# A change to a kernel

A Trainium2 kernel in Tile. Each change is traced through the code before it is run; then its result is given, and at the end why.

## The inputs

From the reference program:

~~~python
D_MODEL = 1024
BATCH = 1
SEQ = 256
DEPTH = 2
HEAD_DIM = 64
H_MLA = 8
H_MOBA = 8
MLA_WIDTH = H_MLA * HEAD_DIM
MOBA_WIDTH = H_MOBA * HEAD_DIM
D_MIX = MLA_WIDTH + MOBA_WIDTH
Q_LORA = 256
KV_LORA = 128
NOPE_DIM = 64
ROPE_DIM = 32
V_DIM = HEAD_DIM
QK_DIM = NOPE_DIM + ROPE_DIM
ROPE_THETA = 10000.0
MOBA_BLOCK = 256
MOBA_TOPK = 3
Q_BLOCK = 128
MOBA_Q_CHUNK = 64
N_BUCKETS = 32
REL_MAX_DIST = 4096
EPS = 1e-6
IN_SPLITS = (Q_LORA, KV_LORA, ROPE_DIM, MLA_WIDTH, MOBA_WIDTH, MOBA_WIDTH, MOBA_WIDTH, MOBA_WIDTH)
IN_OFFSETS = (Q_LORA,
              Q_LORA + KV_LORA,
              Q_LORA + KV_LORA + ROPE_DIM,
              Q_LORA + KV_LORA + ROPE_DIM + MLA_WIDTH,
              Q_LORA + KV_LORA + ROPE_DIM + MLA_WIDTH + MOBA_WIDTH,
              Q_LORA + KV_LORA + ROPE_DIM + MLA_WIDTH + 2 * MOBA_WIDTH,
              Q_LORA + KV_LORA + ROPE_DIM + MLA_WIDTH + 3 * MOBA_WIDTH)
kernel_name = "hybrid_mla_moba_adaln_block"
def setup_inputs(seed: int = 0) -> dict:
    key = jax.random.key(seed)
    ks = jax.random.split(key, 20)
    f32 = jnp.float32
    nrm = lambda k, shape, s: jax.random.normal(k, shape, f32) * s
    return {
        "x": nrm(ks[0], (BATCH, SEQ, D_MODEL), 1.0),
        "c": nrm(ks[1], (BATCH, D_MODEL), 1.0),
        "positions": jnp.broadcast_to(jnp.arange(SEQ, dtype=jnp.int32), (BATCH, SEQ)),
        "norm_g": 1.0 + nrm(ks[2], (DEPTH, D_MODEL), 0.05),
        "w_ada": nrm(ks[3], (DEPTH, D_MODEL, 3 * D_MODEL), 0.5 * D_MODEL ** -0.5),
        "b_ada": nrm(ks[4], (DEPTH, 3 * D_MODEL), 0.01),
        "w_in": nrm(ks[5], (DEPTH, D_MODEL, D_IN), D_MODEL ** -0.5),
        "mla_q_norm_g": 1.0 + nrm(ks[6], (DEPTH, Q_LORA), 0.05),
        "mla_w_uq": nrm(ks[7], (DEPTH, Q_LORA, H_MLA * QK_DIM), Q_LORA ** -0.5),
        "mla_kv_norm_g": 1.0 + nrm(ks[8], (DEPTH, KV_LORA), 0.05),
        "mla_w_ukv": nrm(ks[9], (DEPTH, KV_LORA, H_MLA * (NOPE_DIM + V_DIM)), KV_LORA ** -0.5),
        "mla_q_g": 1.0 + nrm(ks[10], (DEPTH, QK_DIM), 0.05),
        "mla_k_g": 1.0 + nrm(ks[11], (DEPTH, QK_DIM), 0.05),
        "moba_q_g": 1.0 + nrm(ks[12], (DEPTH, HEAD_DIM), 0.05),
        "moba_k_g": 1.0 + nrm(ks[13], (DEPTH, HEAD_DIM), 0.05),
        "w_out": nrm(ks[14], (DEPTH, D_MIX, D_MODEL), D_MIX ** -0.5),
        "rel_bias": nrm(ks[15], (N_BUCKETS, H_MOBA), 0.5),
    }
def setup_inputs(seed=0):
    import zlib
    import numpy as np
    out = dict(_drawn_inputs(seed))
    spreads = {}
    factors = {'norm_g': 7.515,
     'b_ada': 8.0,
     'mla_q_norm_g': 8.0,
     'mla_kv_norm_g': 8.0,
     'mla_q_g': 8.0,
     'mla_k_g': 8.0,
     'moba_q_g': 8.0,
     'moba_k_g': 8.0,
     'rel_bias': 3.187}
    for name, (base, spread) in spreads.items():
        noise = np.random.default_rng([zlib.crc32(name.encode()), seed]).standard_normal(out[name].shape)
        drawn = base * np.exp(spread * noise) if base else spread * noise
        out[name] = __import__('jax').numpy.asarray(drawn.astype(out[name].dtype))
    for name, factor in factors.items():
        out[name] = (out[name] * factor).astype(out[name].dtype)
    return out
~~~

## The kernel

This version passes the check below. Parts that the changes do not touch are left out, as marked.

~~~python
from contextlib import ExitStack
import numpy as np
import concourse.bass as bass
import concourse.tile as tile
from concourse import mybir
from concourse._compat import with_exitstack
from concourse.masks import make_identity
F32 = mybir.dt.float32
F32R = mybir.dt.float32r
I32 = mybir.dt.int32
AF = mybir.ActivationFunctionType
ALU = mybir.AluOpType
AX = mybir.AxisListType
PSUM = bass.MemoryType.PSUM
S = 256
NT = 2
D = 1024
KT = 8
DEPTH = 2
H = 8
HD = 64
QKD = 96
EPS = 1e-6
NEG = -1e38
# ... lines 25 to 109 stand in the diff
    for bits in (8, 19, 30):
        v = np.floor(rest * 2.0 ** bits) / 2.0 ** bits
        parts.append(float(v))
        rest -= v
    parts.append(float(np.float32(rest)))
    for i in range(2):
        V.tensor_scalar(kk[:, i], angf, float(np.float32(1.0 / two_pi)), 0.25 * i, op0=ALU.mult, op1=ALU.add)
        V.tensor_copy(rr[:, i], angf)
    V.tensor_scalar(kk, kk, MAGIC, MAGIC, op0=ALU.add, op1=ALU.subtract)
    V.tensor_scalar(kh, kk, 1.0 / 4096.0, MAGIC, op0=ALU.mult, op1=ALU.add)
    V.tensor_scalar(kh, kh, MAGIC, 4096.0, op0=ALU.subtract, op1=ALU.mult)
    V.tensor_tensor(kl, kk, kh, op=ALU.subtract)
    for v in parts:
        for k in (kh, kl):
            V.scalar_tensor_tensor(rr, k, -v, rr, op0=ALU.mult, op1=ALU.add)
# ... lines 125 to 183 stand in the diff
    def plan(key, src, c0, n):
        pieces.extend((key, a, src, c0, n) for a in range(KT // 2))
    def emit_pieces(upto):
        while emitted[0] < min(upto, len(pieces)):
            key, a, src, c0, n = pieces[emitted[0]]
            nm = f"{key[0]}{key[1]}_{a}"
            raw = wp.tile([128, 2, 512], F32, tag="raw", bufs=RAW, name=f"raw_{nm}")
            hi = wp.tile([128, 2, 512], F32R, tag="whi", bufs=8, name=f"whi_{nm}")
            lo = wp.tile([128, 2, 512], F32R, tag="wlo", bufs=8, name=f"wlo_{nm}")
            nc.sync.dma_start(raw[:, :, 0:n], src[a * 256:(a + 1) * 256, c0:c0 + n]
# ... lines 194 to 198 left out
    def piece(key, a):
        if (key, a) not in halves:
            emit_pieces(next(i for i, p in enumerate(pieces) if p[:2] == (key, a)) + 1)
        i, hi, lo = halves[key, a]
        emit_pieces(i + 1 + AHEAD)
        return hi, lo
    def mm3(o, xh, xl, wh, wl, start, stop):
        T.matmul(o, lhsT=xh, rhs=wh, start=start, stop=False)
        T.matmul(o, lhsT=xh, rhs=wl, start=False, stop=False)
        T.matmul(o, lhsT=xl, rhs=wh, start=False, stop=stop)
# ... lines 209 to 214 stand in the diff
        plan(("bv", l), w_in[l], C_VB, 512)
        for a in range(KT // 2):
            for i in range(2):
                pieces.append(((f"o{i}", l), a, w_out[l], 512 * i, 512))
    ss = [cp.tile([128, 16], F32, name=f"ss{l}") for l in range(DEPTH)]
    gate = [None, None]
# ... lines 221 to 234 stand in the diff
                                  .rearrange("(k p) n -> p k n", p=128))
                for i in range(4):
                    T.matmul(p_[32 * i:32 * i + 32, 0:256], lhsT=crep[:, 4 * a + i], rhs=st[:, i],
# ... lines 238 to 244 stand in the diff
    def ada_ss(l, w, j):
        acc = wp.tile([128, 512], F32, tag="acc", bufs=2, name=f"acc{l}{j}{w}")
        c0 = w * D + j * 512
        for a in range(4):
            st = wp.tile([128, 2, 512], F32, tag="raw", bufs=RAW, name=f"ada_{l}{j}{w}{a}")
            nc.sync.dma_start(st, w_ada[l, a * 256:(a + 1) * 256, c0:c0 + 512]
                              .rearrange("(k p) n -> p k n", p=128))
            for i in range(2):
                k = 2 * a + i
                if k == 0:
                    V.tensor_scalar(acc, st[:, 0], cs[:, 0:1], None, op0=ALU.mult)
# ... lines 256 to 262 stand in the diff
        ss_finish(l, w, 4 * j, p_, 4)
    def ada_gate(l):
        g_ = cp.tile([128, D], F32, tag="gate", bufs=1, name=f"gate{l}")
        gate[l] = g_
        for j in range(2):
            acc = wp.tile([128, 512], F32, tag="acc", bufs=2, name=f"acg{l}{j}")
            c0 = 2 * D + j * 512
            G.memset(acc, 0.0)
            G.dma_start(acc[0:1], b_ada[l:l + 1, c0:c0 + 512])
            for a in range(4):
                st = wp.tile([128, 2, 512], F32, tag="raw", bufs=RAW, name=f"adag_{l}{j}{a}")
                nc.sync.dma_start(st, w_ada[l, a * 256:(a + 1) * 256, c0:c0 + 512]
                                  .rearrange("(k p) n -> p k n", p=128))
                for i in range(2):
# ... lines 277 to 283 stand in the diff
        main = list(main)
        fill = [list(f) for f in fill]
        done = [0] * len(fill)
        for i, step in enumerate(main):
            step()
            for n, f in enumerate(fill):
                while done[n] < len(f) * (i + 1) / len(main):
                    f[done[n]]()
                    done[n] += 1
    def steps(gen, n):
        return [lambda: next(gen, None)] * n
    h_hi = cp.tile([128, KT, S], F32R, name="h_hi")
    h_lo = cp.tile([128, KT, S], F32R, name="h_lo")
    ga_hi = cp.tile([128, 4, S], F32R, name="ga_hi")
    ga_lo = cp.tile([128, 4, S], F32R, name="ga_lo")
    def g_hi(j, t):
        return (ga_hi if j < 4 else h_hi)[:, j, tok(t)]
# ... lines 301 to 365 stand in the diff
        va = sp.tile([128, NT, H, HD], F32, tag="va", bufs=1, name=f"va{l}")
        cT = sp.tile([128, 3, S], F32, tag="cT", bufs=1, name=f"cT{l}")
        kr = sp.tile([128, NT, 32], F32, tag="kr", bufs=1, name=f"kr{l}")
        krq = sp.tile([128, NT], F32, tag="krq", bufs=1, name=f"krq{l}")
        sg = sp.tile([128, KT, S], F32, tag="sg", bufs=1, name=f"sg{l}")
        uq = []
        for k in range(2):
            u_ = sp.tile([128, 768], F32, tag=("bqT", "bkT")[k], bufs=1, name=f"uq{l}{k}")
            nc.sync.dma_start(u_, mla_w_uq[l, k * 128:(k + 1) * 128])
            uq.append(u_)
        ukv = sp.tile([128, 1024], F32, tag="vb", bufs=1, name=f"ukv{l}")
# ... lines 377 to 399 stand in the diff
                V.tensor_tensor(o.rearrange("p h (o f) -> p h o f", o=2),
                                src[:, :, 16 * half:16 * half + 16].unsqueeze(2).to_broadcast([128, nh, 2, 16]),
                                rope[:, i, l, t, half].rearrange("p (o f) -> p o f", o=2).unsqueeze(1)
                                .to_broadcast([128, nh, 2, 16]), op=ALU.mult)
# ... lines 404 to 410 stand in the diff
                             p_[0:QKD].rearrange("p (h t) -> p h t", h=4), AF.Copy,
                             scale=vec[0:QKD, col:col + 1])
        def mla_q(t):
            qn = sp.tile([128, H, QKD], F32, tag="qn", bufs=2, name=f"qn{l}{t}")
            rp = sp.tile([128, H, 32], F32, tag="rp", bufs=1, name=f"rp{l}{t}")
            sq = sp.tile([128, H, QKD], F32, tag="sq", bufs=1, name=f"sq{l}{t}")
            s8 = sp.tile([128, H], F32, tag="s8", bufs=2, name=f"s8{l}{t}")
# ... lines 418 to 508 stand in the diff
                             rhs=PT[:, hh, b], start=(b == 0), stop=(b == nb - 1))
            gf = oT[:, 0:128]
# ... lines 511 to 589 stand in the diff
    for i in range(384):
        d = 255 - i
        b = 32 if d < 0 else d if d < 16 else 16 + int((d >= edges).sum())
        oh[b, i] = 1.0
    return oh
# ... lines 595 to 600 left out
def kernel(**inputs):
# ... lines 602 to 604 left out
    arrays, args = {}, []
    given = [(n, np.ascontiguousarray(inputs[n])) for n in _INS]
    for name, a in given + [("onehot", _onehot()), ("invf", _INVF)]:
        arrays[f"in_{name}_dram"] = a
        args.append(nc.dram_tensor(f"in_{name}_dram", a.shape, mybir.dt.from_np(a.dtype),
                                   kind="ExternalInput").ap())
    args.append(nc.dram_tensor("out_0_dram", (1, S, D), F32, kind="ExternalOutput").ap())
# ... lines 612 to 615 left out
~~~

## The check

Each version is built for the chip and then run in the instruction-level simulator with its race detector on. The run must end, and the outputs must be finite and agree with the reference within bounds. A version can fail by a data race, a semaphore race, a deadlock, NaN or inf, wrong values, a read of memory that it has not written, or a refusal by the build. The simulator fills memory that was never written with NaN and refuses most reads of bytes that still belong to an earlier tile. Tile gives a tile its slot at its first write; tiles of one tag take their slots in the order in which the code first writes them, while other ready work may be reordered; a deadlock over slots is found when the kernel is built.

## Change 1, to the kernel above

~~~diff
--- before.py
+++ after.py
@@ -25,85 +25,87 @@
 MAGIC = 12582912.0
 PI = 3.1415925
 RAW = 4
-AHEAD = 3
+AHEAD = 4
 C_A, W_A = 0, 416
 C_GA, C_QB, C_KB, C_VB, C_GB = 416, 928, 1440, 1952, 2464
-V_NG, V_B, V_QN, V_KN, V_MQ, V_MK, V_BQ, V_BK, N_V = 0, 16, 48, 52, 54, 56, 58, 60, 62
+V_NG, V_B, N_A = 0, 16, 48
+V_QN, V_KN, V_MQ, V_MK, V_BQ, V_BK, N_B = 0, 4, 6, 8, 10, 12, 14
+EXP_SET = "natural_log_exp_and_others"
 @with_exitstack
 def trunk(ctx, tc, x, c, positions, norm_g, w_ada, b_ada, w_in, mla_q_norm_g, mla_w_uq,
           mla_kv_norm_g, mla_w_ukv, mla_q_g, mla_k_g, moba_q_g, moba_k_g, w_out, rel_bias,
           onehot, invf, out):
     nc = tc.nc
     pool = lambda name, bufs, **kw: ctx.enter_context(tc.tile_pool(name=name, bufs=bufs, **kw))
+    ctx.enter_context(tc.manual_schedule())
     cp = pool("cp", 1)
     wp = pool("wp", 1)
     sp = pool("sp", 1)
     pp = pool("pp", 1, space=PSUM)
     dp = pool("dp", 1, space=bass.MemoryType.DRAM)
     V, A, T, G = nc.vector, nc.scalar, nc.tensor, nc.gpsimd
-    def ps(tag, bufs, name, shape=(128, 512)):
-        return pp.tile(list(shape), F32, tag=tag, bufs=bufs, name=name)
-    mm = lambda name: ps("mm", 4, name)
-    tr = lambda name: ps("tr", 4, name)
-    tmp = wp.tile([128, 1024], F32, tag="raw", bufs=RAW, name="tmp")
-    c8 = tmp[0:8, 0:128]
+    def bank(name):
+        return pp.tile([128, 512], F32, tag="ps", bufs=8, name=name)
+    tmp = sp.tile([128, 1024], F32, tag="sg", bufs=1, name="tmp")
+    c8, rows_a, rows_b = tmp[0:8, 0:128], tmp[0:N_A, 128:256], tmp[0:N_B, 256:384]
+    invf_s, pos_f = tmp[:, 384:400], tmp[:, 400:400 + NT]
+    ang = tmp[:, 416:448].rearrange("p (t f) -> p t f", t=NT)
+    grope = tmp[:, 448:448 + 64 * DEPTH].rearrange("p (i l f) -> p i l f", i=2, l=DEPTH)
+    rr, kk, kh, kl, sc = (tmp[:, 576 + 64 * i:640 + 64 * i].rearrange("p (s f) -> p s f", s=2) for i in range(5))
+    pos_i = cp.tile([128, NT], I32, name="pos_i")
+    xs = cp.tile([128, NT, D], F32, name="xs")
     A.dma_start(c8, c[0].rearrange("(k p) -> k p", p=128))
-    xs = cp.tile([128, NT, D], F32, name="xs")
+    A.dma_start(pos_i, positions[0].rearrange("(t p) -> p t", p=128))
+    A.dma_start(invf_s, bass.AP(tensor=invf.tensor, offset=invf.offset, ap=[[0, 128], [1, 16]]))
+    A.dma_start(rows_a[V_NG:V_NG + 16], norm_g.rearrange("l (k p) -> (l k) p", p=128))
+    for l in range(DEPTH):
+        A.dma_start(rows_a[V_B + 16 * l:V_B + 16 * l + 16], b_ada[l, 0:2 * D].rearrange("(k p) -> k p", p=128))
     for t in range(NT):
         nc.sync.dma_start(xs[:, t], x[0, t * 128:(t + 1) * 128, :])
-    pos_i = cp.tile([128, NT], I32, name="pos_i")
-    G.dma_start(pos_i, positions[0].rearrange("(t p) -> p t", p=128))
-    invf_s = tmp[:, 416:432]
-    G.dma_start(invf_s, bass.AP(tensor=invf.tensor, offset=invf.offset, ap=[[0, 128], [1, 16]]))
     ident = cp.tile([128, 128], F32, name="ident")
     make_identity(nc, ident)
-    ones = cp.tile([128, 128], F32, name="ones")
-    G.memset(ones, 1.0)
-    rows = tmp[0:N_V, 128:256]
-    G.memset(rows, 1.0)
-    A.dma_start(rows[V_NG:V_NG + 16], norm_g.rearrange("l (k p) -> (l k) p", p=128))
-    for l in range(DEPTH):
-        A.dma_start(rows[V_B + 16 * l:V_B + 16 * l + 16],
-                    b_ada[l, 0:2 * D].rearrange("(k p) -> k p", p=128))
-    G.dma_start(rows[V_QN:V_QN + 4], mla_q_norm_g.rearrange("l (k p) -> (l k) p", p=128))
-    G.dma_start(rows[V_KN:V_KN + 2], mla_kv_norm_g)
-    G.dma_start(rows[V_MQ:V_MQ + 2, 0:64], mla_q_g[:, 0:64])
-    G.dma_start(rows[V_MK:V_MK + 2, 0:64], mla_k_g[:, 0:64])
-    for a in (0, 64):
-        G.dma_start(rows[V_BQ:V_BQ + 2, a:a + 64], moba_q_g)
-        G.dma_start(rows[V_BK:V_BK + 2, a:a + 64], moba_k_g)
-    grope = tmp[:, 256:256 + 64 * DEPTH].rearrange("p (i l f) -> p i l f", i=2, l=DEPTH)
+    sel = cp.tile([128, 1], F32, name="sel")
+    G.memset(sel, 0.0)
+    for i in range(4):
+        G.memset(sel[32 * i:32 * i + 1], 1.0)
+    eps_s = cp.tile([128, 1], F32, name="eps_s")
+    G.memset(eps_s, EPS)
+    G.memset(rows_b, 1.0)
+    G.dma_start(rows_b[V_QN:V_QN + 4], mla_q_norm_g.rearrange("l (k p) -> (l k) p", p=128))
+    G.dma_start(rows_b[V_KN:V_KN + 2], mla_kv_norm_g)
+    G.dma_start(rows_b[V_MQ:V_MQ + 2, 0:64], mla_q_g[:, 0:64])
+    G.dma_start(rows_b[V_MK:V_MK + 2, 0:64], mla_k_g[:, 0:64])
     for i, g in enumerate((mla_q_g, mla_k_g)):
         for l in range(DEPTH):
             G.dma_start(grope[:, i, l], bass.AP(tensor=g.tensor, offset=g.offset + l * QKD + 64,
                                                 ap=[[0, 128], [1, 32]]))
-    oh_s = wp.tile([33, 384], F32, tag="raw", bufs=RAW, name="oh_s")
-    G.dma_start(oh_s, onehot)
+    for a in (0, 64):
+        G.dma_start(rows_b[V_BQ:V_BQ + 2, a:a + 64], moba_q_g)
+        G.dma_start(rows_b[V_BK:V_BK + 2, a:a + 64], moba_k_g)
+    ones = cp.tile([128, 128], F32, name="ones")
+    G.memset(ones, 1.0)
     rb_s = cp.tile([33, H], F32, name="rb_s")
     G.memset(rb_s, NEG)
     G.dma_start(rb_s[0:32], rel_bias)
-    ct_ps = tr("ct_ps")
+    oh_s = sp.tile([33, 384], F32, tag="PT", bufs=3, name="oh_s")
+    G.dma_start(oh_s, onehot)
+    cmask = cp.tile([128, S], F32, name="cmask")
+    G.memset(cmask, 0.0)
+    G.affine_select(out=cmask, in_=cmask, pattern=[[-1, S]], compare_op=ALU.is_ge, fill=NEG,
+                    base=128, channel_multiplier=1)
+    flip = cp.tile([128, 128], F32, name="flip")
+    G.memset(flip, 0.0)
+    G.affine_select(out=flip, in_=flip, pattern=[[1, 128]], compare_op=ALU.not_equal, fill=1.0,
+                    base=-127, channel_multiplier=1)
+    ct_ps = bank("ct_ps")
     T.transpose(ct_ps[:, 0:8], c8, ident[0:8, 0:8])
     cs = cp.tile([128, KT], F32, name="cs")
     A.activation(cs, ct_ps[:, 0:8], AF.Silu)
     crep = cp.tile([128, KT, 32], F32, name="crep")
     V.tensor_copy(crep, cs.unsqueeze(2).to_broadcast([128, KT, 32]))
-    sel = cp.tile([128, 1], F32, name="sel")
-    G.memset(sel, 0.0)
-    for i in range(4):
-        G.memset(sel[32 * i:32 * i + 1], 1.0)
-    vt_ps = tr("vt_ps")
-    T.transpose(vt_ps[:, 0:N_V], rows, ident[0:N_V, 0:N_V])
-    vec = cp.tile([128, N_V], F32, name="vec")
-    V.tensor_copy(vec, vt_ps[:, 0:N_V])
-    V.tensor_scalar(vec[:, V_MQ:V_MQ + 2], vec[:, V_MQ:V_MQ + 2], QKD ** -0.5, None, op0=ALU.mult)
-    V.tensor_scalar(vec[:, V_BQ:V_BQ + 2], vec[:, V_BQ:V_BQ + 2], HD ** -0.5, None, op0=ALU.mult)
-    pos_f = tmp[:, 432:432 + NT]
     V.tensor_copy(pos_f, pos_i)
-    ang = tmp[:, 384:416].rearrange("p (t f) -> p t f", t=NT)
     V.tensor_tensor(ang, pos_f.unsqueeze(2).to_broadcast([128, NT, 16]),
                     invf_s.unsqueeze(1).to_broadcast([128, NT, 16]), op=ALU.mult)
-    rr, kk, kh, kl, sc = (tmp[:, 448 + 64 * i:512 + 64 * i].rearrange("p (s f) -> p s f", s=2) for i in range(5))
     angf = ang.rearrange("p t f -> p (t f)")
     two_pi = 2.0 * np.pi
     parts, rest = [], two_pi
@@ -125,59 +127,57 @@
     V.tensor_scalar(rr[:, 1], rr[:, 1], float(np.float32(0.5 * np.pi)), None, op0=ALU.add)
     V.tensor_scalar(rr, rr, PI, -PI, op0=ALU.min, op1=ALU.max)
     A.activation(sc, rr, AF.Sin)
-    loaded = [None]
-    def load_exp():
-        loaded[0] = A.preload_act_table_set("natural_log_exp_and_others")
-        tc.keep_in_program_order(loaded[0])
-    def act(*args, **kw):
-        tc.add_manual_dep(A.activation(*args, **kw).ins, loaded[0].ins.name,
-                          mybir.DependencyInfo(mybir.DependencyClass.NoSync, mybir.DependencyReason.DATA),
-                          reason="table")
-    load_exp()
+    A.preload_act_table_set(EXP_SET)
+    vec_a = cp.tile([128, N_A], F32, name="vec_a")
+    vec = cp.tile([128, N_B], F32, name="vec")
+    def columns(dst, src, n):
+        p_ = bank("vec_ps")
+        T.transpose(p_[:, 0:n], src, ident[0:n, 0:n])
+        V.tensor_copy(dst, p_[:, 0:n])
     rope = cp.tile([128, 2, DEPTH, NT, 2, 32], F32, name="rope")
-    sc4 = sc.rearrange("p s (t f) -> p s t f", t=NT)
-    for i in range(2):
-        for l in range(DEPTH):
-            for half, out_half, s, sign in ((0, 0, 1, 1.0), (0, 1, 0, 1.0), (1, 0, 0, -1.0), (1, 1, 1, 1.0)):
-                V.scalar_tensor_tensor(
-                    rope[:, i, l, :, half, 16 * out_half:16 * out_half + 16], sc4[:, s], sign,
-                    grope[:, i, l, 16 * half:16 * half + 16].unsqueeze(1).to_broadcast([128, NT, 16]),
-                    op0=ALU.mult, op1=ALU.mult)
-    cmask = cp.tile([128, S], F32, name="cmask")
-    G.memset(cmask, 0.0)
-    G.affine_select(out=cmask, in_=cmask, pattern=[[-1, S]], compare_op=ALU.is_ge, fill=NEG,
-                    base=128, channel_multiplier=1)
-    e_ps = tr("e_ps")
-    T.matmul(e_ps[0:H, 0:384], lhsT=rb_s, rhs=oh_s, start=True, stop=True)
-    e_sb = wp.tile([H, 384], F32, tag="raw", bufs=RAW, name="e_sb")
-    A.copy(e_sb, e_ps[0:H, 0:384])
+    def rope_tables():
+        columns(vec, rows_b, N_B)
+        V.tensor_scalar(vec[:, V_MQ:V_MQ + 2], vec[:, V_MQ:V_MQ + 2], QKD ** -0.5, None, op0=ALU.mult)
+        V.tensor_scalar(vec[:, V_BQ:V_BQ + 2], vec[:, V_BQ:V_BQ + 2], HD ** -0.5, None, op0=ALU.mult)
+        sc4 = sc.rearrange("p s (t f) -> p s t f", t=NT)
+        for i in range(2):
+            for l in range(DEPTH):
+                for half, out_half, s, sign in ((0, 0, 1, 1.0), (0, 1, 0, 1.0), (1, 0, 0, -1.0), (1, 1, 1, 1.0)):
+                    V.scalar_tensor_tensor(
+                        rope[:, i, l, :, half, 16 * out_half:16 * out_half + 16], sc4[:, s], sign,
+                        grope[:, i, l, 16 * half:16 * half + 16].unsqueeze(1).to_broadcast([128, NT, 16]),
+                        op0=ALU.mult, op1=ALU.mult)
+    bt = cp.tile([128, H, S], F32, name="bt")
     e_d = dp.tile([H, 384], F32, name="e_d")
-    nc.sync.dma_start(e_d, e_sb)
-    flip = tmp[:, 768:896]
-    G.memset(flip, 0.0)
-    G.affine_select(out=flip, in_=flip, pattern=[[1, 128]], compare_op=ALU.not_equal, fill=1.0,
-                    base=-127, channel_multiplier=1)
-    bt = cp.tile([128, H, S], F32, name="bt")
-    for i in range(2):
-        br = wp.tile([128, 4, S], F32, tag="raw", bufs=RAW, name=f"br{i}")
-        nc.sync.dma_start(br, bass.AP(tensor=e_d.tensor, offset=e_d.offset + i * 4 * 384,
-                                      ap=[[1, 128], [384, 4], [1, S]]))
-        for g in range(2):
-            p_ = tr(f"bt{i}{g}")
-            T.matmul(p_, lhsT=flip, rhs=br[:, 2 * g:2 * g + 2].rearrange("p h j -> p (h j)"),
-                     start=True, stop=True)
-            A.copy(bt[:, 4 * i + 2 * g:4 * i + 2 * g + 2], p_.rearrange("p (h j) -> p h j", h=2))
+    def bias_1():
+        e_ps = bank("e_ps")
+        T.matmul(e_ps[0:H, 0:384], lhsT=rb_s, rhs=oh_s, start=True, stop=True)
+        e_sb = sp.tile([H, 384], F32, tag="PT", bufs=3, name="e_sb")
+        A.copy(e_sb, e_ps[0:H, 0:384])
+        A.dma_start(e_d, e_sb)
+        br = []
+        for i in range(4):
+            b_ = sp.tile([128, 2, S], F32, tag="P", bufs=4, name=f"br{i}")
+            A.dma_start(b_, bass.AP(tensor=e_d.tensor, offset=e_d.offset + i * 2 * 384,
+                                    ap=[[1, 128], [384, 2], [1, S]]))
+            br.append(b_)
+        return br
+    def bias_2(br, i):
+        p_ = bank(f"bt{i}")
+        T.matmul(p_, lhsT=flip, rhs=br[i].rearrange("p h j -> p (h j)"), start=True, stop=True)
+        A.copy(bt[:, 2 * i:2 * i + 2], p_.rearrange("p (h j) -> p h j", h=2))
     def rsqrt(r, ssq, n):
         shp = list(r.shape)
-        m = sp.tile(shp, F32, tag="rs_m", bufs=3, name="rs_m")
-        u = sp.tile(shp, F32, tag="rs_u", bufs=3, name="rs_u")
-        V.tensor_scalar(m, ssq, 1.0 / n, EPS, op0=ALU.mult, op1=ALU.add)
-        act(u, m, AF.Ln)
-        act(r, u, AF.Exp, scale=-0.5)
-        V.tensor_tensor(u, r, r, op=ALU.mult)
-        V.tensor_tensor(u, u, m, op=ALU.mult)
-        V.tensor_scalar(u, u, -0.5, 1.5, op0=ALU.mult, op1=ALU.add)
-        V.tensor_tensor(r, r, u, op=ALU.mult)
+        hm = sp.tile(shp, F32, tag="rs_m", bufs=4, name="rs_m")
+        u = sp.tile(shp, F32, tag="rs_u", bufs=4, name="rs_u")
+        A.activation(u, ssq, AF.Ln, scale=1.0 / n, bias=eps_s)
+        A.activation(r, u, AF.Exp, scale=-0.5)
+        V.tensor_scalar(hm, ssq, -0.5 / n, -0.5 * EPS, op0=ALU.mult, op1=ALU.add)
+        def newton():
+            V.tensor_tensor(u, r, r, op=ALU.mult)
+            V.tensor_tensor(u, u, hm, op=ALU.mult)
+            V.scalar_tensor_tensor(r, u, 1.5, r, op0=ALU.add, op1=ALU.mult)
+        return newton
     def bc(ap, n):
         return ap.unsqueeze(len(ap.shape)).to_broadcast(list(ap.shape) + [n])
     pieces, emitted, halves = [], [0], {}
@@ -209,6 +209,8 @@
     for l in range(DEPTH):
         plan(("a", l), w_in[l], C_A, W_A)
         plan(("ga", l), w_in[l], C_GA, 512)
+        if l == 0:
+            pieces[:] = [pieces[4 * (i % 2) + i // 2] for i in range(8)]
         plan(("gb", l), w_in[l], C_GB, 512)
         plan(("bq", l), w_in[l], C_QB, 512)
         plan(("bk", l), w_in[l], C_KB, 512)
@@ -221,14 +223,15 @@
     def ss_finish(l, w, j, p_, n):
         o = ss[l][:, w * 8 + j:w * 8 + j + n]
         b0 = V_B + 16 * l + w * 8 + j
-        V.tensor_tensor(o, p_[:, 0:n], vec[:, b0:b0 + n], op=ALU.add)
+        V.tensor_tensor(o, p_[:, 0:n], vec_a[:, b0:b0 + n], op=ALU.add)
         if w == 1:
-            V.scalar_tensor_tensor(o, o, 1.0, vec[:, V_NG + 8 * l + j:V_NG + 8 * l + j + n],
+            V.scalar_tensor_tensor(o, o, 1.0, vec_a[:, V_NG + 8 * l + j:V_NG + 8 * l + j + n],
                                    op0=ALU.add, op1=ALU.mult)
     def ss_first(j):
+        evs = []
         for w in (1, 0):
             c0 = w * D + j * 256
-            p_ = tr(f"ada0{j}{w}")
+            p_ = bank(f"ada0{j}{w}")
             for a in range(2):
                 st = wp.tile([128, 4, 256], F32, tag="raw", bufs=RAW, name=f"ada0{j}{w}{a}")
                 nc.sync.dma_start(st, w_ada[0, a * 512:(a + 1) * 512, c0:c0 + 256]
@@ -238,7 +241,9 @@
                              start=(a == 0), stop=(a == 1))
             ev = wp.tile([128, 256], F32, tag="acc", bufs=2, name=f"ev{j}{w}")
             A.copy(ev, p_[:, 0:256])
-            q_ = tr(f"adas0{j}{w}")
+            evs.append(ev)
+        for w, ev in zip((1, 0), evs):
+            q_ = bank(f"adas0{j}{w}")
             for b in range(2):
                 T.matmul(q_[:, b:b + 1], lhsT=ev[:, b * 128:(b + 1) * 128], rhs=sel, start=True, stop=True)
             ss_finish(0, w, 2 * j, q_, 2)
@@ -256,7 +261,7 @@
                 else:
                     V.scalar_tensor_tensor(acc, st[:, i], cs[:, k:k + 1], acc, op0=ALU.mult, op1=ALU.add)
             yield
-        p_ = tr(f"adas{l}{j}{w}")
+        p_ = bank(f"adas{l}{j}{w}")
         for b in range(4):
             T.matmul(p_[:, b:b + 1], lhsT=acc[:, b * 128:(b + 1) * 128], rhs=ones[:, 0:1],
                      start=True, stop=True)
@@ -277,7 +282,7 @@
                     k = 2 * a + i
                     V.scalar_tensor_tensor(acc, st[:, i], cs[:, k:k + 1], acc, op0=ALU.mult, op1=ALU.add)
                 yield
-            p_ = tr(f"adag{l}{j}")
+            p_ = bank(f"adag{l}{j}")
             T.matmul(p_, lhsT=ones, rhs=acc, start=True, stop=True)
             A.copy(g_[:, j * 512:(j + 1) * 512], p_)
     def run(main, *fill):
@@ -301,65 +306,68 @@
     def g_lo(j, t):
         return (ga_lo if j < 4 else h_lo)[:, j, tok(t)]
     xrs = []
-    def xr_new(l):
-        xrs[:] = [sp.tile([128, NT, D], F32, tag="qT", bufs=1, name=f"xr{l}")]
     def tok(t):
         return slice(t * 128, (t + 1) * 128)
     def x_norm(l, t):
         ssx = sp.tile([128, 1], F32, tag="ssx", bufs=2, name=f"ssx{l}{t}")
         rx = sp.tile([128, 1], F32, tag="rx", bufs=2, name=f"rx{l}{t}")
         A.activation(xrs[0][:, t], xs[:, t], AF.Square, accum_out=ssx)
-        rsqrt(rx, ssx, D)
+        newton = rsqrt(rx, ssx, D)
+        yield
+        newton()
         V.tensor_scalar(xrs[0][:, t], xs[:, t], rx, None, op0=ALU.mult)
+        yield
     def h_T(l, t, k0, nk):
-        p_ = tr(f"htr{l}{t}{k0}")
+        p_ = bank(f"htr{l}{t}{k0}")
         hf = p_.rearrange("p (k t) -> p k t", k=4)
         for i in range(nk):
-            T.transpose(p_[:, i * 128:(i + 1) * 128], xrs[0][:, t, (k0 + i) * 128:(k0 + i + 1) * 128], ident)
+            T.transpose(hf[:, i], xrs[0][:, t, (k0 + i) * 128:(k0 + i + 1) * 128], ident)
         for i in range(nk):
             k = k0 + i
-            V.tensor_scalar(hf[:, i], hf[:, i], ss[l][:, 8 + k:9 + k],
-                            ss[l][:, k:k + 1], op0=ALU.mult, op1=ALU.add)
+            V.tensor_scalar(hf[:, i], hf[:, i], ss[l][:, 8 + k:9 + k], ss[l][:, k:k + 1],
+                            op0=ALU.mult, op1=ALU.add)
         A.copy(h_hi[:, k0:k0 + nk, tok(t)], hf[:, 0:nk])
         V.tensor_tensor(h_lo[:, k0:k0 + nk, tok(t)], hf[:, 0:nk], h_hi[:, k0:k0 + nk, tok(t)].bitcast(F32),
                         op=ALU.subtract)
-    def proj_steps(key, n, o, ts_=range(NT)):
-        def step(a):
-            hi, lo = piece(key, a)
-            for i in range(2):
-                for t in ts_:
-                    k = 2 * a + i
-                    mm3(o[t][:, 0:n], h_hi[:, k, tok(t)], h_lo[:, k, tok(t)], hi[:, i, 0:n], lo[:, i, 0:n],
-                        k == 0, k == KT - 1)
-        return [lambda a=a: step(a) for a in range(KT // 2)]
-    def gate_steps(key, o):
-        def step(a):
-            hi, lo = piece(key, a)
-            for i in range(2):
-                k = 2 * a + i
-                for j in range(4):
-                    js = slice(j * 128, (j + 1) * 128)
-                    oj = o[j // 2][:, (j % 2) * S:(j % 2 + 1) * S]
-                    T.matmul(oj, lhsT=hi[:, i, js], rhs=h_hi[:, k], start=(k == 0 and j % 2 == 0), stop=False)
-                    T.matmul(oj, lhsT=hi[:, i, js], rhs=h_lo[:, k], start=False, stop=False)
-                    T.matmul(oj, lhsT=lo[:, i, js], rhs=h_hi[:, k], start=False,
-                             stop=(k == KT - 1 and j % 2 == 1))
-        return [lambda a=a: step(a) for a in range(KT // 2)]
+    def proj_units(key, n, o, ts_=range(NT)):
+        def unit(k):
+            hi, lo = piece(key, k // 2)
+            for t in ts_:
+                mm3(o[t][:, 0:n], h_hi[:, k, tok(t)], h_lo[:, k, tok(t)], hi[:, k % 2, 0:n], lo[:, k % 2, 0:n],
+                    k == 0, k == KT - 1)
+        return [lambda k=k: unit(k) for k in range(KT)]
+    def gate_units(key, o):
+        def unit(k):
+            hi, lo = piece(key, k // 2)
+            for j in range(4):
+                js = slice(j * 128, (j + 1) * 128)
+                oj = o[j // 2][:, (j % 2) * S:(j % 2 + 1) * S]
+                T.matmul(oj, lhsT=hi[:, k % 2, js], rhs=h_hi[:, k], start=(k == 0 and j % 2 == 0), stop=False)
+                T.matmul(oj, lhsT=hi[:, k % 2, js], rhs=h_lo[:, k], start=False, stop=False)
+                T.matmul(oj, lhsT=lo[:, k % 2, js], rhs=h_hi[:, k], start=False,
+                         stop=(k == KT - 1 and j % 2 == 1))
+        return [lambda k=k: unit(k) for k in range(KT)]
     def banks(nm, n=2):
-        return [mm(f"{nm}{i}") for i in range(n)]
-    xr_new(0)
-    x_norm(0, 0)
-    x_norm(0, 1)
+        return [bank(f"{nm}{i}") for i in range(n)]
+    columns(vec_a, rows_a, N_A)
+    xrs[:] = [sp.tile([128, NT, D], F32, tag="qT", bufs=1, name="xr0")]
+    xn = [x_norm(0, t) for t in range(NT)]
+    for g in xn:
+        next(g)
+    ss_first(0)
+    for g in xn:
+        next(g)
     za = banks("za0")
     zg = banks("zga0")
-    a_steps, g_steps = proj_steps(("a", 0), W_A, za), gate_steps(("ga", 0), zg)
+    a_units, g_units = proj_units(("a", 0), W_A, za), gate_units(("ga", 0), zg)
     for j in range(4):
-        ss_first(j)
         for t in range(NT):
             h_T(0, t, 2 * j, 2)
-        a_steps[j]()
         if j < 3:
-            g_steps[j]()
+            ss_first(j + 1)
+        for u in (a_units[2 * j], a_units[2 * j + 1]) + ((g_units[2 * j], g_units[2 * j + 1]) if j < 3 else ()):
+            u()
+    rope_tables()
     for l in range(DEPTH):
         qT = sp.tile([QKD, H, S], F32, tag="qT", bufs=1, name=f"qT{l}")
         kT = sp.tile([QKD, H, S], F32, tag="kT", bufs=1, name=f"kT{l}")
@@ -377,23 +385,27 @@
         nc.sync.dma_start(ukv, mla_w_ukv[l])
         def latents(t):
             z = za[t]
-            cn = sp.tile([128, 384], F32, tag="sq", bufs=1, name=f"cn{l}{t}")
+            cn = sp.tile([128, 384], F32, tag="cn", bufs=2, name=f"cn{l}{t}")
             s2 = sp.tile([128, 2], F32, tag="s2", bufs=2, name=f"s2{l}{t}")
             r2 = sp.tile([128, 2], F32, tag="r2", bufs=2, name=f"r2{l}{t}")
             A.activation(cn[:, 0:256], z[:, 0:256], AF.Square, scale=2.0 ** -0.5, accum_out=s2[:, 0:1])
             A.activation(cn[:, 256:384], z[:, 256:384], AF.Square, accum_out=s2[:, 1:2])
+            newton = rsqrt(r2, s2, 128)
             A.copy(kr[:, t], z[:, 384:416])
             A.activation(cn[:, 0:32], z[:, 384:416], AF.Square, accum_out=krq[:, t:t + 1])
-            rsqrt(r2, s2, 128)
+            yield
+            newton()
             V.tensor_scalar(cn[:, 0:256], z[:, 0:256], r2[:, 0:1], None, op0=ALU.mult)
             V.tensor_scalar(cn[:, 256:384], z[:, 256:384], r2[:, 1:2], None, op0=ALU.mult)
-            p_ = tr(f"ctr{l}{t}")
+            yield
+            p_ = bank(f"ctr{l}{t}")
             for k in range(3):
                 T.transpose(p_[:, k * 128:(k + 1) * 128], cn[:, k * 128:(k + 1) * 128], ident)
             for k in range(3):
                 col = V_QN + 2 * l + k if k < 2 else V_KN + l
                 V.tensor_scalar(cT[:, k, tok(t)], p_[:, k * 128:(k + 1) * 128],
                                 vec[:, col:col + 1], None, op0=ALU.mult)
+            yield
         def rope_mul(dst, src, i, t, nh):
             tm = sp.tile([128, H, 32], F32, tag="rtm", bufs=2, name=f"rtm{l}{i}{t}")
             for o, half in ((dst, 0), (tm[:, 0:nh], 1)):
@@ -404,7 +416,7 @@
             V.tensor_tensor(dst, dst, tm[:, 0:nh], op=ALU.add)
         def heads_T(src, dst, t, col):
             for g in range(2):
-                p_ = tr(f"qtr{l}{t}{g}{col}")
+                p_ = bank(f"qtr{l}{t}{g}{col}")
                 for h in range(4):
                     T.transpose(p_[0:QKD, h * 128:(h + 1) * 128], src[:, 4 * g + h], ident)
                 A.activation(dst[:, 4 * g:4 * g + 4, tok(t)],
@@ -418,91 +430,114 @@
             r8 = sp.tile([128, H], F32, tag="r8", bufs=2, name=f"r8{l}{t}")
             q = []
             for g in range(2):
-                o = mm(f"q{l}{t}{g}")
+                o = bank(f"q{l}{t}{g}")
                 for k in range(2):
                     T.matmul(o[:, 0:384], lhsT=cT[:, k, tok(t)], rhs=uq[k][:, g * 384:(g + 1) * 384],
                              start=(k == 0), stop=(k == 1))
                 q.append(o[:, 0:384].rearrange("p (h d) -> p h d", h=4))
                 A.activation(sq[:, 4 * g:4 * g + 4], q[g], AF.Square)
                 rope_mul(rp[:, 4 * g:4 * g + 4], q[g][:, :, 64:96], 0, t, 4)
+            yield
             V.tensor_reduce(s8, sq, axis=AX.X, op=ALU.add)
-            rsqrt(r8, s8, QKD)
+            newton = rsqrt(r8, s8, QKD)
+            yield
+            newton()
             for g in range(2):
                 V.tensor_tensor(qn[:, 4 * g:4 * g + 4, 0:64], q[g][:, :, 0:64], bc(r8[:, 4 * g:4 * g + 4], 64),
                                 op=ALU.mult)
             V.tensor_tensor(qn[:, :, 64:96], rp, bc(r8, 32), op=ALU.mult)
+            yield
             heads_T(qn, qT, t, V_MQ + l)
+            yield
         def mla_kv(t):
             kn = sp.tile([128, H, QKD], F32, tag="qn", bufs=2, name=f"kn{l}{t}")
             krr = sp.tile([128, 1, 32], F32, tag="krr", bufs=2, name=f"krr{l}{t}")
             sq = sp.tile([128, H, 64], F32, tag="sq", bufs=1, name=f"sk{l}{t}")
             s8 = sp.tile([128, H], F32, tag="s8", bufs=2, name=f"s8k{l}{t}")
             r8 = sp.tile([128, H], F32, tag="r8", bufs=2, name=f"r8k{l}{t}")
-            rope_mul(krr, kr[:, t].unsqueeze(1), 1, t, 1)
             kv = []
             for g in range(2):
-                o = mm(f"kv{l}{t}{g}")
+                o = bank(f"kv{l}{t}{g}")
                 T.matmul(o, lhsT=cT[:, 2, tok(t)], rhs=ukv[:, g * 512:(g + 1) * 512], start=True, stop=True)
                 kv.append(o.rearrange("p (h d) -> p h d", h=4))
                 A.activation(sq[:, 4 * g:4 * g + 4], kv[g][:, :, 0:64], AF.Square)
                 A.copy(va[:, t, 4 * g:4 * g + 4], kv[g][:, :, 64:128])
+            rope_mul(krr, kr[:, t].unsqueeze(1), 1, t, 1)
+            yield
             V.tensor_reduce(s8, sq, axis=AX.X, op=ALU.add)
             V.tensor_scalar(s8, s8, krq[:, t:t + 1], None, op0=ALU.add)
-            rsqrt(r8, s8, QKD)
+            newton = rsqrt(r8, s8, QKD)
+            yield
+            newton()
             for g in range(2):
                 V.tensor_tensor(kn[:, 4 * g:4 * g + 4, 0:64], kv[g][:, :, 0:64], bc(r8[:, 4 * g:4 * g + 4], 64),
                                 op=ALU.mult)
             V.tensor_tensor(kn[:, :, 64:96], krr.to_broadcast([128, H, 32]), bc(r8, 32), op=ALU.mult)
+            yield
             heads_T(kn, kT, t, V_MK + l)
+            yield
         def moba_qk(z, dst, t, col):
-            zv = z.rearrange("p (h d) -> p h d", h=H)
+            zv = z[t].rearrange("p (h d) -> p h d", h=H)
             sq = sp.tile([128, H, HD], F32, tag="sq", bufs=1, name=f"sqb{l}{t}{col}")
             s8 = sp.tile([128, H], F32, tag="s8", bufs=2, name=f"s8b{l}{t}{col}")
             r8 = sp.tile([128, H], F32, tag="r8", bufs=2, name=f"r8b{l}{t}{col}")
             bn = sp.tile([128, H, HD], F32, tag="qn", bufs=2, name=f"bn{l}{t}{col}")
             A.activation(sq, zv, AF.Square)
             V.tensor_reduce(s8, sq, axis=AX.X, op=ALU.add)
-            rsqrt(r8, s8, HD)
+            yield
+            newton = rsqrt(r8, s8, HD)
+            yield
+            newton()
             V.tensor_tensor(bn, zv, bc(r8, HD), op=ALU.mult)
-            p_ = tr(f"btr{l}{t}{col}")
+            yield
+            p_ = bank(f"btr{l}{t}{col}")
             bf = bn.rearrange("p h d -> p (h d)")
             for j in range(4):
                 T.transpose(p_[:, j * 128:(j + 1) * 128], bf[:, j * 128:(j + 1) * 128], ident)
             A.activation(dst[:, :, tok(t)], p_.rearrange("p (j t) -> p j t", j=4), AF.Copy,
                          scale=vec[:, col:col + 1])
-        def attend(t, j):
+            yield
+        def scores(t, js):
+            nk = 128 * (t + 1)
+            off = S - nk
+            moba = js[0] >= 4
+            sb = banks(f"s{l}{t}{js[0]}", 1 + moba)
+            r, todo = [], []
+            for i, j in enumerate(js):
+                P_ = sp.tile([128, 2, S], F32, tag="P", bufs=4, name=f"P{l}{t}{j}")
+                sm = sp.tile([128, 2, 2], F32, tag="sm", bufs=4, name=f"sm{l}{t}{j}")
+                r.append((P_, sm))
+                for hh in range(2):
+                    h = 2 * (j % 4) + hh
+                    if moba:
+                        so = sb[hh][:, i * S:i * S + nk]
+                        ds_ = slice(64 * hh, 64 * hh + 64)
+                        T.matmul(so, lhsT=bqT[ds_, j - 4, tok(t)], rhs=bkT[ds_, j - 4, 0:nk], start=True, stop=True)
+                    else:
+                        so = sb[0][:, hh * S:hh * S + nk]
+                        T.matmul(so, lhsT=qT[:, h, tok(t)], rhs=kT[:, h, 0:nk], start=True, stop=True)
+                    todo.append((so, bt[:, h, off:S] if moba else cmask[:, off:S], P_[:, hh, 0:nk], sm, hh))
+            for so, mk, p, sm, hh in todo:
+                V.tensor_tensor_reduce(out=p, in0=so, in1=mk, scale=-1.0, scalar=3e38, op0=ALU.add, op1=ALU.min,
+                                       accum_out=sm[:, 0, hh:hh + 1])
+                A.activation(p, p, AF.Exp, scale=-1.0, bias=sm[:, 0, hh:hh + 1], accum_out=sm[:, 1, hh:hh + 1])
+            return r
+        def attend(t, j, P_, sm):
             nb = t + 1
             nk = 128 * nb
-            off = S - nk
-            P_ = sp.tile([128, 2, S], F32, tag="P", bufs=4, name=f"P{l}{t}{j}")
-            PT = sp.tile([128, 2, 2, 128], F32, tag="PT", bufs=3, name=f"PT{l}{t}{j}")
-            sm = sp.tile([128, 2, 2], F32, tag="sm", bufs=3, name=f"sm{l}{t}{j}")
-            sps = tr(f"s{l}{t}{j}")
-            for hh in range(2):
-                so = sps[:, hh * S:hh * S + nk]
-                if j < 4:
-                    h = 2 * j + hh
-                    T.matmul(so, lhsT=qT[:, h, tok(t)], rhs=kT[:, h, 0:nk], start=True, stop=True)
-                    mk = cmask[:, off:S]
-                else:
-                    ds_ = slice(64 * hh, 64 * hh + 64)
-                    T.matmul(so, lhsT=bqT[ds_, j - 4, tok(t)], rhs=bkT[ds_, j - 4, 0:nk], start=True, stop=True)
-                    mk = bt[:, 2 * (j - 4) + hh, off:S]
-                V.tensor_tensor_reduce(out=P_[:, hh, 0:nk], in0=so, in1=mk, scale=-1.0, scalar=3e38,
-                                       op0=ALU.add, op1=ALU.min, accum_out=sm[:, 0, hh:hh + 1])
-                act(P_[:, hh, 0:nk], P_[:, hh, 0:nk], AF.Exp, scale=-1.0,
-                    bias=sm[:, 0, hh:hh + 1], accum_out=sm[:, 1, hh:hh + 1])
             V.reciprocal(sm[:, 1], sm[:, 1])
             for hh in range(2):
                 V.tensor_scalar(P_[:, hh, 0:nk], P_[:, hh, 0:nk], sm[:, 1, hh:hh + 1], None, op0=ALU.mult)
-            p_ = tr(f"ptr{l}{t}{j}")
+            PT = sp.tile([128, 2, 2, 128], F32, tag="PT", bufs=3, name=f"PT{l}{t}{j}")
+            p_ = bank(f"ptr{l}{t}{j}")
             pv = p_.rearrange("p (h b t) -> p h b t", h=2, b=2)
             for hh in range(2):
                 for b in range(nb):
                     T.transpose(pv[:, hh, b], P_[:, hh, b * 128:(b + 1) * 128], ident)
             A.copy(PT[:, :, 0:nb], pv[:, :, 0:nb])
+            yield
             vv = va if j < 4 else vb
-            oT = tr(f"oT{l}{t}{j}")
+            oT = bank(f"oT{l}{t}{j}")
             for b in range(nb):
                 for hh in range(2):
                     T.matmul(oT[64 * hh:64 * hh + 64, 0:128], lhsT=vv[:, b, 2 * (j % 4) + hh],
@@ -511,79 +546,120 @@
             V.tensor_tensor(gf, gf, sg[:, j, tok(t)], op=ALU.mult)
             A.copy(g_hi(j, t), gf)
             V.tensor_tensor(g_lo(j, t), gf, g_hi(j, t).bitcast(F32), op=ALU.subtract)
-        def attend_steps(t, js):
-            return [lambda j=j: attend(t, j) for j in js]
-        def out_steps(y, ts_, as_):
-            def step(a, t, i):
+            yield
+        def out_units(y, ts_, as_):
+            def unit(a, t, i):
                 hi, lo = piece((f"o{i}", l), a)
                 for kk in range(2):
                     k = 2 * a + kk
                     mm3(y[t][i], g_hi(k, t), g_lo(k, t), hi[:, kk], lo[:, kk], k == 0, k == KT - 1)
-            return [lambda a=a, t=t, i=i: step(a, t, i) for a in as_ for t in ts_ for i in range(2)]
-        def residual(y, t):
-            for i in range(2):
-                cs_ = slice(512 * i, 512 * i + 512)
-                V.tensor_tensor(y[t][i], y[t][i], gate[l][:, cs_], op=ALU.mult)
-                V.tensor_tensor(xs[:, t, cs_], xs[:, t, cs_], y[t][i], op=ALU.add)
-                if l == DEPTH - 1:
-                    nc.sync.dma_start(out[0, tok(t), cs_], xs[:, t, cs_])
+            return [lambda a=a, t=t, i=i: unit(a, t, i) for t in ts_ for i in range(2) for a in as_]
+        def residual(y, t, i):
+            cs_ = slice(512 * i, 512 * i + 512)
+            V.tensor_tensor(y[t][i], y[t][i], gate[l][:, cs_], op=ALU.mult)
+            V.tensor_tensor(xs[:, t, cs_], xs[:, t, cs_], y[t][i], op=ALU.add)
+            if l == DEPTH - 1:
+                nc.sync.dma_start(out[0, tok(t), cs_], xs[:, t, cs_])
         ada = steps(ada_gate(l), 9)
         if l + 1 < DEPTH:
             for j in range(2):
                 for w in (1, 0):
                     ada = ada + steps(ada_ss(l + 1, w, j), 5)
         n3 = len(ada) // 3
-        prep = [f for t in range(NT) for f in (lambda t=t: latents(t), lambda t=t: mla_q(t), lambda t=t: mla_kv(t))]
         if l == 0:
-            gs = g_steps[3:]
+            gs = g_units[6:]
         else:
             zg = banks(f"zga{l}")
-            gs = gate_steps(("ga", l), zg)
+            gs = gate_units(("ga", l), zg)
         def gates_out(i, z):
             for j in range(2):
                 A.copy(sg[:, 4 * i + 2 * j:4 * i + 2 * j + 2], z[j].rearrange("p (j t) -> p j t", j=2))
         zgb = []
-        def gb_start():
-            zgb.extend(banks(f"zgb{l}"))
-        gs = gs + [lambda: gates_out(0, zg), gb_start] + \
-            [lambda a=a: gate_steps(("gb", l), zgb)[a]() for a in range(4)] + [lambda: gates_out(1, zgb)]
-        run(prep, gs, ada[0:n3])
+        gs = gs + [lambda: (gates_out(0, zg), zgb.extend(banks(f"zgb{l}")), gate_units(("gb", l), zgb)[0]())] + \
+            [lambda k=k: gate_units(("gb", l), zgb)[k]() for k in range(1, KT)]
+        lat = [steps(latents(t), 3) for t in range(NT)]
+        qs = [steps(mla_q(t), 4) for t in range(NT)]
+        ks = [steps(mla_kv(t), 4) for t in range(NT)]
+        chain = [lat[0][0], lat[1][0], lat[0][0], lat[1][0], lat[0][0], lat[1][0]]
+        for t in range(NT):
+            chain += [qs[t][0], qs[t][0], ks[t][0], qs[t][0], ks[t][0], qs[t][0], ks[t][0], ks[t][0]]
+        if l == 0:
+            br = bias_1()
+            chain += [lambda i=i: bias_2(br, i) for i in range(4)]
+        run(chain, gs, ada[0:n3])
+        gates_out(1, zgb)
         A.activation(sg, sg, AF.Silu)
-        load_exp()
+        A.preload_act_table_set(EXP_SET)
         vb = sp.tile([128, NT, H, HD], F32, tag="vb", bufs=1, name=f"vb{l}")
         bqT = sp.tile([128, 4, S], F32, tag="bqT", bufs=1, name=f"bqT{l}")
         bkT = sp.tile([128, 4, S], F32, tag="bkT", bufs=1, name=f"bkT{l}")
-        def moba_steps():
+        def pipeline(t_js):
+            n = len(t_js)
+            made, gens = {}, {}
+            def slot(i):
+                if i < n and i not in made:
+                    t, j = t_js[i]
+                    m = 1 + (j >= 4)
+                    for d, r in enumerate(scores(t, [j + d for d in range(m)])):
+                        made[i + d] = r
+                for d in (1, 2):
+                    if 0 <= i - d < n:
+                        if d == 1:
+                            gens[i - 1] = attend(*t_js[i - 1], *made[i - 1])
+                        next(gens[i - d])
+            return [lambda i=i: slot(i) for i in range(n + 2)]
+        zb = {}
+        def moba_units():
             r = []
-            for nm, dst, col in (("bq", bqT, V_BQ + l), ("bk", bkT, V_BK + l)):
-                z = []
-                r.append(lambda z=z, nm=nm: z.extend(banks(f"z{nm}{l}")))
-                r += [lambda a=a, z=z, nm=nm: proj_steps((nm, l), 512, z)[a]() for a in range(4)]
-                r += [lambda t=t, z=z, dst=dst, col=col: moba_qk(z[t], dst, t, col) for t in range(NT)]
-            z = []
-            r.append(lambda z=z: z.extend(banks(f"zbv{l}")))
-            r += [lambda a=a, z=z: proj_steps(("bv", l), 512, z)[a]() for a in range(4)]
-            r += [lambda t=t, z=z: A.copy(vb[:, t], z[t].rearrange("p (h d) -> p h d", h=H)) for t in range(NT)]
+            for nm in ("bq", "bk", "bv"):
+                zb[nm] = []
+                r += [lambda k=k, nm=nm: (zb[nm].extend(banks(f"z{nm}{l}")) if k == 0 else None,
+                                          proj_units((nm, l), 512, zb[nm])[k]()) for k in range(KT)]
             return r
-        run(attend_steps(0, range(4)) + attend_steps(1, range(4)), moba_steps(), ada[n3:2 * n3])
+        units = moba_units()
+        pipe = pipeline([(t, j) for t in range(NT) for j in range(4)])
+        prep = []
+        for nm, dst, col in (("bq", bqT, V_BQ + l), ("bk", bkT, V_BK + l)):
+            z = zb[nm]
+            gen = [moba_qk(z, dst, t, col) for t in range(NT)]
+            prep += [lambda g=g: next(g) for _ in range(4) for g in gen]
+        run(units[0:8], pipe[0:3], ada[n3:n3 + n3 // 2])
+        run(units[8:24], pipe[3:], prep, ada[n3 + n3 // 2:2 * n3])
+        for t in range(NT):
+            A.copy(vb[:, t], zb["bv"][t].rearrange("p (h d) -> p h d", h=H))
         y = [banks(f"y{l}{t}") for t in range(NT)]
-        run(attend_steps(0, range(4, 8)), out_steps(y, (0, 1), (0, 1)), ada[2 * n3:])
-        run(attend_steps(1, range(4, 8)), out_steps(y, (0,), (2, 3)))
-        residual(y, 0)
-        if l + 1 < DEPTH:
-            xr_new(l + 1)
-            x_norm(l + 1, 0)
-            h_T(l + 1, 0, 0, 4)
-            h_T(l + 1, 0, 4, 4)
-        run(out_steps(y, (1,), (2, 3)))
-        residual(y, 1)
-        if l + 1 < DEPTH:
-            x_norm(l + 1, 1)
-            za = banks(f"za{l + 1}")
-            run(proj_steps(("a", l + 1), W_A, za, (0,)))
-            h_T(l + 1, 1, 0, 4)
-            h_T(l + 1, 1, 4, 4)
-            run(proj_steps(("a", l + 1), W_A, za, (1,)))
+        pipe = pipeline([(t, j) for t in range(NT) for j in range(4, 8)])
+        run(pipe, out_units(y, (0, 1), (0, 1)), ada[2 * n3:])
+        last = l + 1 == DEPTH
+        u = out_units(y, (0,), (2, 3))
+        run(u[0:2])
+        residual(y, 0, 0)
+        run(u[2:4])
+        residual(y, 0, 1)
+        u = out_units(y, (1,), (2, 3))
+        if last:
+            run(u[0:2])
+            residual(y, 1, 0)
+            run(u[2:4])
+            residual(y, 1, 1)
+            break
+        xrs[:] = [sp.tile([128, NT, D], F32, tag="qT", bufs=1, name=f"xr{l + 1}")]
+        xn = [x_norm(l + 1, t) for t in range(NT)]
+        run(u[0:2])
+        next(xn[0])
+        residual(y, 1, 0)
+        next(xn[0])
+        run(u[2:4])
+        h_T(l + 1, 0, 0, 4)
+        h_T(l + 1, 0, 4, 4)
+        residual(y, 1, 1)
+        za = banks(f"za{l + 1}")
+        next(xn[1])
+        run(proj_units(("a", l + 1), W_A, za, (0,)))
+        next(xn[1])
+        h_T(l + 1, 1, 0, 4)
+        h_T(l + 1, 1, 4, 4)
+        run(proj_units(("a", l + 1), W_A, za, (1,)))
 def _onehot():
     edges = np.array([23, 32, 46, 64, 91, 128, 182])
     oh = np.zeros((33, 384), np.float32)
~~~

### Trace

1. Hunks in order.
 - Constants: `AHEAD` 3→4, vector columns split into `N_A`=48 and `N_B`=14.
 - Setup: `tc.manual_schedule()`; one PSUM tag `ps` with 8 banks replaces `mm`/`tr`; `tmp` moves to tag `sg`, `oh_s` to `PT`, `flip` into `cp`; `eps_s` is new.
 - `rope_tables`, `bias_1`, `bias_2` become deferred functions; `br` uses tag `P`, `e_sb` uses `PT`.
 - `rsqrt` returns `newton`; `rs_m`/`rs_u` get 4 buffers.
 - Pieces of layer 0 are interleaved; `ss_first` keeps two `ev` tiles.
 - `x_norm`, `latents`, `mla_q`, `mla_kv`, `moba_qk`, `attend` become generators; `cn` gets its own tag with 2 buffers; `sm` goes to 4.
 - `scores` plus `pipeline`; units in place of steps; the tail is reordered.

2. Setup bytes in `tmp`: c8 0:128, rows_a 128:256, rows_b 256:384, invf 384:400, pos_f 400:402, ang 416:448, grope 448:576, five 64-wide blocks 576:896. Nothing overlaps and 896 ≤ 1024. Are all 48 rows of `rows_a` written? `norm_g` gives 16 and the two `b_ada` DMAs give 16 each, so yes. `rows_b` is memset to 1.0 on 14 rows before its DMAs, so columns 64:128 of `V_MQ`/`V_MK` hold 1.0.

3. Who writes `vec_a` and `vec` before use? `columns(vec_a, rows_a, N_A)` precedes `ss_first(0)`, the first reader through `ss_finish`. `rope_tables()` writes `vec` and `rope` after the first j loop and before `latents`. Column bases agree: `V_B + 16*l + w*8 + j` peaks at 47.

4. Does `sg` take the slot of `tmp` too early? The last reads of `tmp` (`sc4`, `grope`, `rows_b`) are in `rope_tables`; the first write of `sg` is `gates_out(0, zg)` inside the later `run(chain, ...)`. The wait points backwards in the program.

5. `rsqrt`: `hm` = -0.5(ssq/n+EPS), then `u = r*r*hm`, then `(u+1.5)*r`. That is the same Newton step as before. The Ln takes scale 1/n and bias `eps_s`, a [128,1] SBUF operand, which the Trainium skill page on ScalarE activation LUTs allows. `latents` scales by 2^-0.5 before squaring, so dividing by 128 gives the mean over 256.

6. Weight slots, 8 for `whi` and 8 for `wlo`: can `AHEAD`=4 ask for a ninth while an old piece is still needed? Layer 0 order is a0, ga0, a1, ga1, and so on. At a3 (index 6), emission goes to 11, with 6..10 live. For `o` let b be its first index; the order is o0a0 b, o1a0 b+1, o0a1 b+2, o1a1 b+3, then b+4..b+7. Units of `(0,1),(0,1)` run t0 i0 a0 (emit to b+5), t0 i0 a1 (b+7), t0 i1 a0 (b+6, nothing), t0 i1 a1 (b+8). Live are b..b+7, exactly eight; the t1 units emit nothing more and finish b..b+3.

7. The next group, t0 with a 2 and 3, reaches b+12 through o1a3 (b+7): b+4..b+11 live, eight again. The t1 group emits nothing. Layer 1 `a` for t0 reaches b+11, emission to b+16, live b+8..b+15, eight; its t1 pass adds none. No ninth is asked for. `raw` tiles are read by their consumers close to each load; the lines completing `emit_pieces` are not printed.

8. PSUM, eight banks. First loop: `za` 2 + `zg` 2, plus at most two of `ada0`/`adas`/`htr` at a time. Chain: `za` is finished by the third latent segments; q 2 + kv 2 overlap only until `newton` of q, with `zg` or `zgb` 2 (replaced after `gates_out(0)` reads), so 6 plus a transient. Each `heads_T` bank is read in the segment that writes it.

9. MoBA projections: main step i advances prep by one. bq preparation takes steps 0..7; its `newton` segments, steps 4 and 5, end `zbq`. `zbk` completes at i=7 and its preparation begins at i=8 as `zbv` opens. Persistent banks are at most 4. Last attention phase: `y` 4 + `sb` 2, and `sb` is read before `ptr` and `oT` are written. At most 7 are live.

10. `pipeline` by hand, moba, n=8. Slot 0 makes 0,1; slot 1 starts attend 0; slot 2 makes 2,3 while P1 is unread (three P live of 4), then attends 1 and finishes 0. Slot 8 attends 7 and finishes 6; slot 9 finishes 7. PT has two live of 3, `sm` three of 4. These generators are advanced as often as they yield: attend 2, latents 3, mla_q/mla_kv/moba_qk 4.

11. Do concurrent row tiles meet in one bank? `sb[hh]` gives partitions 0:64 and 64:128 separate banks; the Trainium skill page on PSUM warns against different row tiles writing one bank, and this avoids it. The two j in one bank each use `start=True` with no later accumulation, so cleared written-bits harm nothing.

12. Single-buffer tags. `sq`: q writes in segment 0 and reduces in segment 1, before kv segment 0; moba reduces in the writing segment. `qT`: xr0 ends at `h_T` j=3, qT0 follows; xr1 begins after layer 0 scores. `vb`/`ukv` and `bqT`/`uq` switch after the chain. `ev` has two live of 2. `br` takes all four P, and `bias_2` at the chain's end reads them before `scores` writes P.

13. Data order: layer 1 `h_T` for token tile 0 overwrites `h_hi` after the t0 output units; `x_norm(1,1)` starts after both `residual(y,1,*)`. `ga3` runs as `g_units[6:]`. Gate and `ss[1]` end with `ada[2*n3:]`. Activation tables are preloaded after Sin and after Silu, in ScalarE program order.

14. SBUF bytes per partition, 32-byte padding. cp: xs 8192, h 16384, ga 8192, bt 8192, gate 4096, rope 2048, crep 1024, cmask 1024, ident/ones/flip 1536, vec_a/vec/ss 384, five small ones 160: 51232. wp: 16384 + 65536 + 4096 = 86016. sp: sg, qT, kT, P 32768; PT and qn 12288; va, bqT, bkT, vb 16384; cT, cn, sq 9216; rtm 2048; rp 1024; small ones 1312: 75040. The sum is 212288. 224 KiB less the 16 KiB scratch is 212992, as the Trainium skill page on SBUF has it; 704 bytes remain, unless the builder keeps constants there.

15. Weighing: every slot wait, bank and generator count closes. The riskiest new access is the write of the eighth `whi` in step 6, closed by the counts of steps 6 and 7, which never ask for a ninth; the tight SBUF sum is second. The forecast is a pass, with the build (space or slots) as the residual danger.

Verdict before the run: it passes the check (chance of passing: 77 in 100).

### Result

The version passed the check.

## Why change 1 passed

A near version deadlocked:

~~~text
DeadlockException: Deadlock detected!
Tile ada_1001_1435 (needed by I-1436, InstDMACopy from kernel.py::255) is waiting for a slot of tag 'raw' of pool 'wp' (bufs=4); all of that tag's slots are held by ada_1000_1335, raw_bv0_1_1281, raw_bv0_2_1339, raw_bv0_3_1390.
Tile sqb0110_1276 (needed by I-1280, InstActivation from kernel.py::485) is waiting for a slot of tag 'sq' of pool 'sp' (bufs=1); all of that tag's slots are held by sqb0010_1258.
If the tiles on a line above must be live at the same time, raise bufs= for their tag or give some of them another tag.
  line 673, in kernel: with tile.TileContext(nc) as tc:
~~~

From that version to this one (the hunks that bear on the fault; 2 others are left out):

~~~diff
--- before.py
+++ after.py
@@ -484,6 +484,6 @@
             bn = sp.tile([128, H, HD], F32, tag="qn", bufs=2, name=f"bn{l}{t}{col}")
             A.activation(sq, zv, AF.Square)
-            yield
             V.tensor_reduce(s8, sq, axis=AX.X, op=ALU.add)
+            yield
             newton = rsqrt(r8, s8, HD)
             yield
~~~

The change could most easily have broken at `sq`, which has one slot: `tag="sq", bufs=1`. `prep += [lambda g=g: next(g) for _ in range(4) for g in gen]` runs the first segment of t=0, then that of t=1, before either continues. In `moba_qk` the passing version puts `V.tensor_reduce(s8, sq, axis=AX.X, op=ALU.add)` ahead of the first `yield`, so the only reader of one tile is in the program before the next tile is first written.

In the near version the `yield` stood between `A.activation(sq, zv, AF.Square)` and the reduce. Its message shows `sqb0110_1276`, needed by I-1280, waiting while `sqb0010_1258` held the slot. The reduce that frees that slot came later.

How the circle closes is likely, not printed: VectorE work in between, such as the `g_lo` subtract, needs ScalarE's copy to `g_hi`, which is queued behind I-1280, and the reduce sits behind that VectorE work. The `raw` line is likely a consequence of the same stall.

The rule comes from the message and the stated slot rule: a tile gets its slot at its first write, in code order. The moves to `scores` and `pipeline` are not needed to explain the `sq` wait.

On a chip. No chip run of this version is shown, and a pass in the simulator leaves that open.

The trace in hindsight. The forecast was right. Step 12 decided it: "moba reduces in the writing segment", though in a few words, while step 15 ranked the eighth `whi` and the space sum as the chief risks.

Step 3 is false in "peaks at 47": with l=1, w=1, j=4 the expression is 16+16+8+4 = 44, and n=4 makes 47 the last column read. Nothing follows from it. Step 2's ranges are float32 columns of `tmp`, not bytes. Step 13 is false for the gate of layer 0: there `ada` has 9 + 4·5 = 29 entries and `n3` is 9, so the nine gate steps are `ada[0:n3]` and end in the chain; only `ss[1]`, and in layer 1 the gate, end with `ada[2*n3:]`. Both are before `residual`, so nothing follows from that either.

The pass settles step 14's doubt about the space only so far: the build found room for the 212288 bytes. It also settles the weight and PSUM slot counts for the build. Step 7's remark on `raw` rested on left-out lines of `emit_pieces`; the pass shows only that no deadlock arose there.

To carry over. When, under `tc.manual_schedule()`, a function becomes a generator and two instances are interleaved, check for every one-buffer tag that the tile's last reader stands before the `yield` at which the other instance may write the next tile of that tag.
